# A change to a kernel

A Trainium2 kernel in raw Bass. Each change is traced through the code before it is run; then its result is given, and at the end why.

## The inputs

From the reference program:

~~~python
D_MODEL = 2048
BATCH = 1
SEQ = 256
DEPTH = 1
DEC_BATCH = 8
DEC_SEQ = 4
PAST_LEN = 1024
PAGE_SIZE = 128
GLA_HEADS = 4
GLA_DK = D_MODEL // 16
GLA_DV = D_MODEL // 8
GLA_GATE_RANK = 16
GLA_TAU = 16.0
GLA_CHUNK = 32
FOX_HEADS = 8
FOX_DH = D_MODEL // 16
Q_BLOCK = 128
N_GROUPS = 4
EXPERTS_PER_GROUP = 4
N_EXPERTS = N_GROUPS * EXPERTS_PER_GROUP
TOP_K_IN_GROUP = 2
D_EXPERT = D_MODEL // 4
RMS_EPS = 1e-6
GLA_KW = GLA_HEADS * GLA_DK
GLA_VW = GLA_HEADS * GLA_DV
FOX_W = FOX_HEADS * FOX_DH
IN_SPLIT = (GLA_KW, GLA_KW, GLA_VW, GLA_VW, GLA_GATE_RANK, FOX_W, FOX_W, FOX_W, FOX_HEADS, D_MODEL, D_MODEL)
D_IN = sum(IN_SPLIT)
kernel_name = 'hybrid_gla_fox_hmoe_step'
~~~

The reference program's inputs, by name, type and shape:

~~~text
x_prompt: float32 [1, 256, 2048]
x_sample: float32 [8, 4, 2048]
cache_k: float32 [1, 80, 128, 8, 128]
cache_v: float32 [1, 80, 128, 8, 128]
cache_logf: float32 [1, 80, 128, 8]
state_gla: float32 [1, 8, 4, 128, 256]
page_table: int32 [8, 8]
c_prompt: float32 [1, 2048]
c_sample: float32 [8, 2048]
w_ada: float32 [1, 2048, 12288]
b_ada: float32 [1, 12288]
g_norm1: float32 [1, 2048]
g_norm2: float32 [1, 2048]
g_final: float32 [2048]
w_in: float32 [1, 2048, 10264]
w_a2: float32 [1, 16, 512]
b_a: float32 [1, 512]
b_f: float32 [1, 8]
g_gla_norm: float32 [1, 256]
w_up_a: float32 [1, 1024, 2048]
w_up_b: float32 [1, 1024, 2048]
w_out: float32 [1, 2048, 2048]
w_grp: float32 [1, 2048, 4]
b_grp: float32 [1, 4]
w_exp: float32 [1, 2048, 16]
b_exp: float32 [1, 16]
w_gate_e: float32 [1, 16, 2048, 512]
w_up_e: float32 [1, 16, 2048, 512]
w_down_e: float32 [1, 16, 512, 2048]
~~~

## The kernel

This version passes the check below. Parts that the changes do not touch are left out, as marked.

~~~python
from contextlib import ExitStack
import concourse.bass as bass
from concourse import mybir
ALU = mybir.AluOpType
ACT = mybir.ActivationFunctionType
AX = mybir.AxisListType
F32 = mybir.dt.float32
I32 = mybir.dt.int32
P = 128
D = 2048
KT = D // P
TP = 256
DB, DT = 8, 4
TS = DB * DT
T = TP + TS
NC = 1 + DB
# ... lines 17 to 21 left out
NG, EG = 4, 4
NE = NG * EG
FE = D // 4
TT = 96
NT = T // TT
W = 64
NWIN = NE + (2 * T - NE) // W + 2
NROW = 2 * T + W
EPS = 1e-6
SCALE = float(P) ** -0.5
# ... lines 32 to 36 left out
COL_LRA = COL_QB - 16
COL_FB = COL_QB + 3 * 1024
COL_GA = COL_FB + 8
COL_GB = COL_GA + D
LEVELS = (64, 32, 16, 8, 4, 2, 1)
STEPS = {
# ... lines 43 to 49 stand in the diff
    "dve_step": (
# ... lines 51 to 57 stand in the diff
    return bass.ds(i, n)
def build(nc, io, out):
    with ExitStack() as ctx:
        made = {}
        def sem(name):
            if name not in made:
                made[name] = ctx.enter_context(nc.semaphore(name))
            return made[name]
        reached = {name: 0 for name in STEPS}
        def step(name):
            for engine, names in STEPS.items():
                if name in names:
                    return sem(engine), names.index(name) + 1
        def reach(name):
            s, n = step(name)
            engine = [e for e, names in STEPS.items() if name in names][0]
            assert n == reached[engine] + 1, name
            reached[engine] = n
            return s
# ... lines 77 to 80 left out
        hT = sb("hT", [P, KT, T])
        z = sb("z", [P, 48 * T])
        work2 = sb("work2", [P, 2976])
        ident = sb("ident", [P, P])
        ones = sb("ones", [P, P])
# ... lines 86 to 90 left out
        modT = sb("modT", [P, 6 * KT, NC])
        mod_a = sb("mod_a", [P, KT, NC])
        rstd = sb("rstd", [P, T])
        ms = sb("ms", [P, T])
        brow = sb("brow", [1, 20])
        bfc = sb("bfc", [H_B, 1])
        ptab = sb("ptab", [1, DB * NPG], I32)
        fT = sb("fT", [H_B, T])
        shifted = sb("shifted", [P, TS])
        wtab = sb("wtab", [1, 2 + NWIN], I32)
        eps_col = vcol[:, 150:151]
# ... lines 102 to 108 stand in the diff
        def slot(s):
            return ring[:, (s % SLOTS) * SLOT:(s % SLOTS + 1) * SLOT]
        def ztile(i, n=1):
            return z[:, i * T:(i + n) * T].rearrange("p (n t) -> p n t", t=T)
        qa, ka, va, ra = ztile(0, 4), ztile(4, 4), ztile(8, 8), ztile(16, 8)
        qb, kb, vb = ztile(24, 8), ztile(32, 8), ztile(40, 8)
# ... lines 115 to 122 left out
        xflat = xT[:, :, :].rearrange("p k t -> p (k t)")
        late = xflat[:, 0:2 * D].rearrange("p (n d) -> p n d", n=2)
        c_sig = hT[:, 0:8, :].rearrange("p k t -> p (k t)")[:, 0:D]
        cT = work2[:, 0:KT * 32].rearrange("p (k c) -> p k c", c=32)
        mod_row = work2[:, 512:512 + 3 * 512].rearrange("p (j n) -> p j n", j=3)
        w_small = work2[:, 2048:2048 + KT * 40].rearrange("p (k n) -> p k n", n=40)
        lraT = work2[0:16, 2688:2688 + T]
# ... lines 130 to 151 left out
        states = ((0, 4, xflat[:, 0:4 * 1024]), (4, 2, work2[:, 0:2 * 1024]), (6, 2, w4[:, 5912:5912 + 2 * 1024]))
        def state_of(b):
            first, _, o = states[(0, 0, 0, 0, 1, 1, 2, 2)[b]]
            return o[:, (b - first) * 1024:(b - first + 1) * 1024].rearrange("p (h v) -> p h v", h=H_A)
        stage = [work2[:, 2048 + i * T:2048 + (i + 1) * T] for i in range(3)]
# ... lines 157 to 165 left out
        kbS = work2[0:TS, 0:1024]
        vbS = work2[0:TS, 1024:2048]
        kT = wk.rearrange("p (g n e) -> p g n e", g=2, n=NPG)
        q4 = w3[:, 240:240 + 1024].rearrange("p (h b t) -> p h b t", h=H_B, b=4)
        pS = xflat[:, 0:2 * 1056].rearrange("p (g n) -> p g n", g=2)
        r_turn = z[:, 32 * T:32 * T + 2 * PAST].rearrange("p (g n) -> p g n", g=2)
        r_rep = xflat[:, 2112:2112 + 2 * PAST].rearrange("p (g n) -> p g n", g=2)
# ... lines 173 to 177 left out
        lf_in = work2[:, 512:1024].rearrange("p (b n h) -> p b n h", b=DB, h=H_B)
        lf_p = work2[:, 1024:1536].rearrange("p (h b n) -> p h b n", b=DB, h=H_B)
        lf_b = work2[:, 512:1024].rearrange("p (h b n) -> p h b n", b=DB, h=H_B)
        lf_p2, lf_b2 = (work2[:, o:o + 512].rearrange("p (a m) -> p a m", a=4) for o in (1024, 512))
        r_all = work2[:, 512:1024].rearrange("p (a n) -> p a n", a=4)
        after = rstd[:, 0:P]
        st_s = w3[:, 200:232]
        hflat = hT[:, :, :].rearrange("p k t -> p (k t)")
        def sig(g):
            return hflat[:, g % 2 * 8 * T:(g % 2 + 1) * 8 * T]
        hTok = z[0:TT, 0:NT * D].rearrange("p (c n) -> p c n", c=NT)
# ... lines 189 to 206 stand in the diff
        gf_row = z[:, 0:D]
        hg = z[0:W, D:2 * D]
        y_out = z[:, 2 * D:2 * D + D // 2]
        up_s = z[0:W, 5120:5632]
        sg = z[0:W, 5632:6144]
        hid = z[0:W, 12288:12800]
        hidT = z[:, 12800:12800 + 4 * W].rearrange("p (f t) -> p f t", f=4)
        hs = work2[:, 0:KT * W].rearrange("p (k t) -> p k t", t=W)
        y_a = ring[:, 0:3 * D].rearrange("p (c n) -> p c n", c=3)
        y_b = ring[:, 3 * D:6 * D].rearrange("p (c n) -> p c n", c=3)
        member = rt[:, 1000:1000 + NT * NE].rearrange("p (c e) -> p c e", c=NT)
        sq2 = z[:, 24 * T:(24 + KT) * T].rearrange("p (k t) -> p k t", t=T)
        V_G1, V_G2, V_GF, V_BA, V_GG = 96, 112, 128, 144, 148
        ADA, WIN, UP, WOUT = 2, 18, 42, 50
# ... lines 221 to 234 left out
        def used(n, turn):
            return sem(f"ring_free{n % SLOTS}"), turn + (freed(n) + 1)
# ... lines 237 to 240 left out
        def _(sp):
            sp.dma_start(c_in[0:1, :], io["c_prompt"]).then_inc(sem("c_loaded"), 16)
            sp.dma_start(c_in[1:NC, :], io["c_sample"]).then_inc(sem("c_loaded"), 16)
# ... lines 244 to 251 left out
            load(brow[:, 0:4], io["b_grp"])
            load(brow[:, 4:20], io["b_exp"])
# ... lines 254 to 275 left out
            for m in range(16):
                sp.wait_ge(sem(f"ring_free{m % 2}"), later_place(m) + 1)
                at = (COL_GA, COL_GB)[m // 8] + m % 8 * 256
                sp.dma_start(slot(m % 2).rearrange("p (k n) -> p k n", k=KT),
                             io["w_in"][0, :, at:at + 256].rearrange("(k p) n -> p k n", p=P)).then_inc(sem(f"ring_full{m % 2}"), 16)
# ... lines 281 to 287 left out
            def pages(b, s):
                name = ("cache_k", "cache_v")[s // 2]
                for n in range(4):
                    pg = sp.value_load(ptab[0:1, ds(b * NPG + (s % 2 * 4 + n), 1)], min_val=0, max_val=io["cache_k"].shape[1] - 1)
                    if n == 0:
                        if s == 2:
                            sp.wait_ge(*step("gla_scratch_free"))
                        sp.wait_ge(sem(f"ring_free{s}"), b + freed_for_pages(s))
                    sp.dma_start(slot(s)[:, n * 1024:(n + 1) * 1024],
                                 io[name][0, ds(pg, 1)].rearrange("a p h d -> (a p) (h d)")).then_inc(sem(f"kv_full{s}"), 16)
# ... lines 298 to 319 left out
            for n in range(1, 8):
                if n == 3:
                    gates_back(1)
                if n == 4:
                    sp.wait_ge(*step("work_free"))
# ... lines 325 to 336 left out
            def expert(e, turn):
                for n in range(6):
                    s = (MOE + n) % SLOTS
                    sp.wait_ge(sem(f"ring_free{s}"), turn + freed(MOE + n))
                    if n < 4:
                        src = io[("w_gate_e", "w_up_e")[n % 2]][0, ds(e, 1)].rearrange("a (p k) n -> p (a k n)", p=P)[:, n // 2 * SLOT:(n // 2 + 1) * SLOT]
                    else:
                        src = io["w_down_e"][0, ds(e, 1)].rearrange("a (p k) n -> p (a k n)", p=P)[:, (n - 4) * SLOT:(n - 3) * SLOT]
                    sp.dma_start(slot(s), src).then_inc(sem(f"ring_full{s}"), 16)
# ... lines 346 to 355 stand in the diff
                e = sp.value_load(wtab[0:1, ds(w + 3, 1)], min_val=0, max_val=NE - 1)
                expert(e, w + 1)
            sp.wait_ge(sem("y_all"), 1)
            y2 = y_rows.rearrange("(r h) n -> r (h n)", h=2)
            for c in range(3):
                n = P if c < 2 else TS
# ... lines 362 to 371 left out
        def _(pool):
            pool.memset(ident[:, :], 0.0)
            pool.memset(ones[:, :], 1.0)
# ... lines 375 to 381 left out
            pool.affine_select(out=ident[:, :], in_=ident[:, :], compare_op=ALU.not_equal, fill=1.0,
                               base=0, pattern=[[-1, P]], channel_multiplier=1).then_inc(sem("ident_ready"), 1)
            pool.affine_select(out=fox_mask[:, :], in_=fox_mask[:, :], compare_op=ALU.is_ge, fill=-BIG, base=0,
                               pattern=[[-1, P]], channel_multiplier=1)
            for h in range(4):
                m = new_mask[32 * h:32 * h + 32, :]
                pool.affine_select(out=m, in_=m, compare_op=ALU.is_ge, fill=BIG, base=0,
                                   pattern=[[-1, TS]], channel_multiplier=1)
                pool.drain()
                pool.affine_select(out=m.rearrange("p (b j) -> p b j", j=DT), in_=m.rearrange("p (b j) -> p b j", j=DT),
                                   compare_op=ALU.is_ge, fill=BIG, base=DT - 1,
                                   pattern=[[DT, DB], [0, DT]], channel_multiplier=-1)
                o = own_seq[32 * h:32 * h + 32, :]
                pool.affine_select(out=o, in_=o, compare_op=ALU.is_ge, fill=0.0, base=0,
                                   pattern=[[-DT, DB]], channel_multiplier=1)
                pool.drain()
                pool.affine_select(out=o, in_=o, compare_op=ALU.is_ge, fill=0.0, base=DT - 1,
                                   pattern=[[DT, DB]], channel_multiplier=-1)
                pool.drain()
            pool.iota(ramp[:, :], pattern=[[-1, 4]], base=4, channel_multiplier=0, allow_small_or_imprecise_dtypes=True)
# ... lines 402 to 404 left out
            pool.dma_start(x_kept, xflat).then_inc(sem("x_kept"), 16)
# ... lines 406 to 409 left out
            pool.affine_select(out=after, in_=ones[:, :], compare_op=ALU.is_gt, fill=0.0, base=0,
                               pattern=[[-1, P]], channel_multiplier=1).then_inc(sem("after_ready"), 1)
            with pool.Fori(0, 4) as i:
                for k in range(KT):
                    pool.wait_ge(sem(f"late_free{k % 2}"), i * 8 + (k // 2 + 1))
                    pool.dma_start(late[:, k % 2, :], io["w_ada"][0, k * P:(k + 1) * P, ds(i * D + 2 * D, D)]).then_inc(sem(f"late_full{k % 2}"), 16)
                    pg = pool.value_load(ptab[0:1, ds(i * 2 * NPG + k, 1)], min_val=0, max_val=io["cache_k"].shape[1] - 1)
                    pool.dma_start(lf_in[:, ds(i * 2 + k // NPG, 1), k % NPG, :].rearrange("p a h -> p (a h)"),
                                   io["cache_logf"][0, ds(pg, 1)].rearrange("a p h -> (a p) h")).then_inc(sem("lf_loaded"), 16)
# ... lines 419 to 421 left out
            for n, b in enumerate(LEVELS):
# ... lines 423 to 425 left out
                pool.affine_select(out=v, in_=v, compare_op=ALU.is_ge, fill=0.0, base=0,
                                   pattern=[[-2 * b, P // (2 * b)], [0, b]], channel_multiplier=1)
                pool.drain()
                pool.affine_select(out=v, in_=v, compare_op=ALU.is_ge, fill=0.0, base=b - 1,
                                   pattern=[[2 * b, P // (2 * b)], [0, b]], channel_multiplier=-1)
# ... lines 431 to 446 left out
            for first, n, o in states:
                pool.dma_start(out["gla_sample"][0, first:first + n].rearrange("b h k v -> k b h v"),
# ... lines 449 to 451 left out
            pool.wait_ge(*step("kv_tok_ready"))
# ... lines 453 to 468 left out
            r_heads = r_rows.rearrange("(m n) k -> m (n k)", n=NPG)
            for g in range(2):
                for j in range(DT):
                    pool.dma_start(r_rep[j:P:DT, g, :], r_heads[32 * g:32 * g + 32, :]).then_inc(sem(f"r_rep_full{g}"), 16)
            pool.wait_ge(*step("ob_ready"))
            pool.dma_start(xflat, x_kept).then_inc(sem("x_back"), 16)
# ... lines 475 to 499 stand in the diff
                pool.indirect_dma_start(hg, None, h_rows, bass.IndirectOffsetOnAxis(ap=take, axis=0)).then_inc(sem("hg_full"), 16)
            pool.wait_ge(sem("h_stored"), 16)
            pool.wait_ge(*step("list_ready"))
            gather(0)
            pool.wait_ge(sem("hs_turned"), 1)
            gather(1)
            windows = pool.value_load(wtab[0:1, 0:1], min_val=NE, max_val=NWIN - 2)
            with pool.Fori(0, windows) as it:
                pool.wait_ge(sem("hs_turned"), it + 2)
                gather(it + 2)
                pool.wait_ge(sem("y_copied"), it + 1)
                pool.tensor_copy(put, listed_i[:, ds(2 * it + 1, 1)])
                pool.drain()
                pool.indirect_dma_start(y_rows, bass.IndirectOffsetOnAxis(ap=put, axis=0), y_out, None).then_inc(sem("y_put"), 16)
                pool.wait_ge(sem("y_put"), 16 * it + 16)
# ... lines 515 to 520 left out
        def _(pe):
            def mm(o, lhsT, rhs, start, stop, free=False):
                return nc.tensor.matmul(o, lhsT, rhs, start=start, stop=stop, skip_group_check=free)
# ... lines 524 to 527 left out
            def tr(o, i):
                n = i.shape[0]
                return nc.tensor.transpose(o, i, ident[0:n, 0:n])
            pe.wait_ge(sem("ident_ready"), 1)
            pe.wait_ge(*step("c_silu"))
            for k in range(KT):
                last = tr(ps[:, 5, k * NC:(k + 1) * NC], c_in[0:NC, k * P:(k + 1) * P])
            last.then_inc(reach("c_turned"), 1)
            pe.wait_ge(sem("x_loaded"), 32)
            for k in range(KT):
                if k >= 4:
                    pe.wait_ge(sem("xT_copied"), k - 3)
                for c in range(2):
                    tr(ps[:, k % 4, c * P:(c + 1) * P], x_in[:, c, k * P:(k + 1) * P])
                tr(ps[:, k % 4, TP:T], x_in[0:TS, 2, k * P:(k + 1) * P]).then_inc(sem("xT_turned"), 1)
            pe.wait_ge(sem("xT_squared"), KT)
            pe.wait_ge(sem("consts_ready"), 1)
            for k in range(KT):
                last = mm(ps[:, 4, 0:T], ones[:, :], sq[:, k, :], k == 0, k == KT - 1)
            last.then_inc(reach("ss1_ready"), 1)
            pe.wait_ge(sem("small_loaded"), 16 * N_SMALL)
            tr(ps[:, 6, 0:96], bada_rows)
            tr(ps[:, 6, 96:150], vec_rows).then_inc(reach("vec_turned"), 1)
            pe.wait_ge(*step("cT_ready"))
            pe.wait_ge(sem("xT_copied"), KT)
            def turn(section, row, bank):
                pe.wait_ge(sem("mod_row_ready"), section + 1)
                for jt in range(4):
                    last = tr(ps[:, bank, jt * P:(jt + 1) * P], mod_row[:, row, jt * P:(jt + 1) * P])
# ... lines 557 to 762 left out
            pe.wait_ge(*step("f_ready"))
# ... lines 764 to 804 left out
            last.then_inc(reach("s_new_ready"), 1)
            pe.wait_ge(*step("s_new_copied"))
            pe.wait_ge(sem("gate_copied"), 32)
            def score(b):
                pe.wait_ge(sem("pt_copied"), b * 5 + 5)
                for g in range(2):
                    pe.wait_ge(sem("keys_turned"), b * 4 + (2 * g + 2))
                    pe.sem_inc(sem("keys_seen"), 1)
                    for part in range(4):
                        for a in range(4):
                            for c in range(4):
                                rows = slice(32 * a, 32 * a + 32)
# ... lines 817 to 831 left out
            def weigh_values(b):
                pe.wait_ge(sem("o_all_ready"), b + 2)
                pe.wait_ge(sem("pt_copied"), b * 5 + 10)
                for half in range(2):
                    pe.wait_ge(sem(f"kv_full{2 + half}"), b * 64 + 128)
# ... lines 837 to 842 left out
                    last.then_inc(sem(f"ring_free{2 + half}"), 1)
# ... lines 844 to 850 left out
            pe.wait_ge(*step("gla_scratch_free"))
# ... lines 852 to 855 left out
            def up_tiles(first, last_n):
                for n in range(first, last_n):
                    g, kind, t = n // 8, n // 4 % 2, n % 4
                    at = UP + 2 * g + kind
                    if t == 0:
                        pe.wait_ge(sem(f"ring_full{at % SLOTS}"), filled(at))
                    pe.wait_ge(sem("up_bank_free"), n + 1)
                    w = slot(at).rearrange("p (k n) -> p k n", k=8)
# ... lines 864 to 866 left out
                    if t == 3:
                        release("up_tile", n + 1, at)
# ... lines 869 to 873 left out
            for g in range(2):
                last = tr(ps[:, 5, g * P:(g + 1) * P], o_all[:, g, :])
            last.then_inc(reach("o_all_turned"), 1)
            pe.wait_ge(*step("ob_ready"))
            up_tiles(4, 32)
            pe.wait_ge(sem("merged"), 17)
            for n in range(KT):
# ... lines 881 to 891 left out
                for k in {8: range(5), KT - 1: range(KT - 5, KT)}.get(n, (n - 4,) if n > 8 else ()):
                    pe.wait_ge(sem("x2_squared"), k + 1)
                    if k == 0:
                        pe.wait_ge(sem("up_bank_free"), 40)
                    last = mm(ps[:, 7, 0:T], ones[:, :], sq2[:, k, :], k == 0, k == KT - 1)
            last.then_inc(reach("ss2_ready"), 1)
# ... lines 898 to 910 stand in the diff
                    n = 4 * c + q
                    if n >= 4:
                        pe.wait_ge(sem("htok_copied"), n - 3)
                    for m in range(4):
                        k = 4 * q + m
                        last = tr(ps[0:TT, 2 + n % 4, m * P:(m + 1) * P], hT[:, k, c * TT:(c + 1) * TT])
                    last.then_inc(sem("htok_turned"), 1)
            pe.wait_ge(*step("member_ready"))
            for c in range(NT):
                o = ps[0:TT, 6, c * NE:(c + 1) * NE]
                for m in range(c):
                    mm(o, ones[0:TT, 0:TT], member[:, m, :], m == 0, False)
                mm(o, before[:, :], member[:, c, :], c == 0, True)
# ... lines 924 to 930 stand in the diff
                    if n < 4:
                        pe.wait_ge(sem("htok_copied"), 9 + n)
                    else:
                        pe.wait_ge(sem("x2_turned_copied"), n - 3)
                    for m in range(4):
                        k = 4 * q + m
                        last = tr(ps[0:t, 2 + n % 4, m * P:(m + 1) * P], xT[:, k, c * P:c * P + t])
                    last.then_inc(sem("x2_turned"), 1)
            pe.wait_ge(sem("gate_spread"), 1)
            for n in range(8):
                if n < 4:
                    pe.wait_ge(sem("x2_turned_copied"), 9 + n)
                else:
                    pe.wait_ge(sem("gate_row_copied"), n - 3)
                for m in range(4):
                    k = 4 * (n % 4) + m
                    if n < 4:
                        last = tr(ps[:, 2 + n % 4, m * P:(m + 1) * P], modT[:, 5 * KT + k, 0:1].to_broadcast([P, P]))
                    else:
                        last = tr(ps[0:TS, 2 + n % 4, m * P:(m + 1) * P], gate_exp[:, k, :])
                last.then_inc(sem("gate_turned"), 1)
            pe.wait_ge(sem("gate_row_copied"), 8)
            def turn_rows():
                for k in range(KT):
                    last = tr(ps[:, 1 + k // 8, (k % 8) * W:(k % 8 + 1) * W], hg.rearrange("t (p k) -> t k p", k=KT)[:, k, :])
# ... lines 956 to 959 left out
            windows = pe.value_load(wtab[0:1, 0:1], min_val=NE, max_val=NWIN - 2)
            with pe.Fori(0, windows) as it:
                pe.wait_ge(sem("hs_ready"), it + 1)
                pe.wait_ge(sem("gate_up_read"), it + 1)
                for half in range(2):
                    for n in (2 * half, 2 * half + 1):
                        pe.wait_ge(sem(f"ring_full{(MOE + n) % SLOTS}"), it * 16 + filled(MOE + n))
                    for k in range(8):
                        for u in range(2):
                            n = 2 * half + u
                            w = slot(MOE + n).rearrange("p (k n) -> p k n", k=8)[:, k, :]
                            last = mm(ps[u * W:(u + 1) * W, 0, :], hs[:, half * 8 + k, :], w, half == 0 and k == 0, half == 1 and k == 7)
                            if k == 7:
                                last.then_inc(sem(f"ring_free{(MOE + n) % SLOTS}"), 1)
                pe.wait_ge(sem("hg_full"), it * 16 + 32)
                pe.sem_inc(sem("hg_seen"), 1)
                turn_rows()
                pe.wait_ge(sem("hid_ready"), it + 1)
                pe.sem_inc(sem("hid_seen"), 1)
                for f in range(4):
                    last = tr(ps[:, 3, f * W:(f + 1) * W], hid.rearrange("t (p f) -> t f p", f=4)[:, f, :])
                last.then_inc(sem("hid_turned"), 1)
                pe.wait_ge(sem("hidT_ready"), it + 1)
                pe.wait_ge(sem("y_bank_free"), it + 1)
                for half in range(2):
                    n = 4 + half
                    pe.wait_ge(sem(f"ring_full{(MOE + n) % SLOTS}"), it * 16 + filled(MOE + n))
                    w = slot(MOE + n).rearrange("p (k n) -> p k n", k=2)
                    for f in range(2):
                        for j in range(2):
                            for u in range(2):
                                at = u * 1024 + j * 512
# ... lines 992 to 995 left out
        def _(act):
            def f(o, i, func, **kw):
                return nc.scalar.activation(o, i, func, **kw)
# ... lines 999 to 1002 left out
            f(c_sig[0:NC, :], c_in[0:NC, :], ACT.Sigmoid).then_inc(reach("c_sig_ready"), 1)
# ... lines 1004 to 1007 left out
            f(ms[:, :], ms[:, :], ACT.Sqrt).then_inc(reach("root1_ready"), 1)
# ... lines 1009 to 1011 left out
            for k in range(KT):
                act.wait_ge(sem("h1_scaled"), k + 1)
                f(hT[:, k, 0:TP], hT[:, k, 0:TP], ACT.Identity, bias=modT[:, k, 0:1]).then_inc(sem("h1_shifted"), 1)
            def win_round(i):
                for n in range(1, 12, 2):
                    act.wait_ge(sem("win_tile"), i * 12 + (n + 1))
                    f(z[:, ds(i * (12 * T) + n * T, T)], ps[:, n % 6, 0:T], ACT.Copy).then_inc(sem("win_bank_free1"), 1)
# ... lines 1019 to 1033 left out
            f(buf[0], buf[0], ACT.Exp, scale=-1.0).then_inc(reach("za_exp"), 1)
            keep_gates(0, 1, 2, 3)
            act.wait_ge(sem("zf_abs"), 1)
            f(ms[0:H_B, :], ms[0:H_B, :], ACT.Exp, scale=-1.0).then_inc(reach("zf_exp"), 1)
# ... lines 1038 to 1052 left out
            f(buf[2], buf[2], ACT.Exp)
            f(buf[3], buf[3], ACT.Exp)
            f(decay, decay, ACT.Exp).then_inc(reach("decay_exp"), 1)
# ... lines 1056 to 1065 left out
            for h in range(H_B):
# ... lines 1067 to 1069 left out
                for q in range(2):
                    lo, n = q * P, P * (q + 1)
                    last = f(prob[:, h % 2, lo:lo + n], ps[:, 1 + h % 2, lo:lo + n], ACT.Exp,
# ... lines 1073 to 1076 left out
            def sample_sequence(b):
                for g in range(2):
                    act.wait_ge(sem("s_max"), b * 2 + (g + 1))
                    f(pE[:, g, PAST:PAST + TS], pS[:, g, PAST:PAST + TS], ACT.Exp, scale=-1.0, bias=st_s[:, 4 * g:4 * g + 1],
                      accum_out=st_s[:, 28 + g:29 + g]).then_inc(sem("s_prob"), 1)
                    f(pE[:, g, 0:PAST].rearrange("p (n a i) -> p a n i", n=NPG, a=4), pS[:, g, 0:PAST].rearrange("p (a n i) -> p a n i", n=NPG, a=4),
                      ACT.Exp, scale=-1.0, bias=st_s[:, 4 * g:4 * g + 1], accum_out=st_s[:, 24 + g:25 + g]).then_inc(sem("s_prob"), 1)
# ... lines 1084 to 1096 left out
            act.dma_start(wrt[:, :, 0:4], io["w_grp"][0].rearrange("(k p) n -> p k n", p=P)).then_inc(sem("router_loaded"), 16)
            act.dma_start(wrt[:, :, 4:20], io["w_exp"][0].rearrange("(k p) n -> p k n", p=P)).then_inc(sem("router_loaded"), 16)
            for k in range(KT):
                act.wait_ge(sem("x2_ready"), k + 1)
                f(sq2[:, k, :], xT[:, k, :], ACT.Square).then_inc(sem("x2_squared"), 1)
            act.wait_ge(*step("ms2_ready"))
            f(ms[:, :], ms[:, :], ACT.Sqrt).then_inc(reach("root2_ready"), 1)
            for k in range(KT):
# ... lines 1105 to 1116 stand in the diff
                f(x2tok[0:t, n // 4, (n % 4) * 512:(n % 4 + 1) * 512], ps[0:t, 2 + n % 4, :], ACT.Copy).then_inc(sem("x2_turned_copied"), 1)
            for n in range(8):
                act.wait_ge(sem("gate_turned"), n + 1)
                o, t = (gate_p, P) if n < 4 else (gate_s, TS)
                f(o[:, (n % 4) * 512:(n % 4 + 1) * 512], ps[0:t, 2 + n % 4, :], ACT.Copy).then_inc(sem("gate_row_copied"), 1)
            def copy_rows(n):
                act.wait_ge(sem("hs_turned"), n)
                for a in range(2):
                    last = f(hs[:, 8 * a:8 * a + 8, :], ps[:, 1 + a, :].rearrange("p (k t) -> p k t", t=W), ACT.Copy)
                last.then_inc(sem("hs_ready"), 1)
            copy_rows(1)
            f(work2[0:1, 2900:2901], work2[0:1, 2900:2901], ACT.Sigmoid)
            act.wait_ge(*step("table_ready"))
            windows = act.value_load(wtab[0:1, 0:1], min_val=NE, max_val=NWIN - 2)
            with act.Fori(0, windows) as it:
                act.wait_ge(*used(MOE + 2, it))
                act.wait_ge(*used(MOE + 3, it))
                f(sg, ps[0:W, 0, :], ACT.Sigmoid).then_inc(sem("sg_ready"), 1)
                copy_rows(it + 2)
# ... lines 1136 to 1142 left out
        def _(v):
            def tt(o, a, b, op):
                return nc.vector.tensor_tensor(o, a, b, op)
            def tsc(o, a, s1, s2, op0, op1=None):
                return nc.vector.tensor_scalar(o, a, s1, s2, op0) if op1 is None else nc.vector.tensor_scalar(o, a, s1, s2, op0, op1)
            def stt(o, a, s, b, op0, op1):
                return nc.vector.scalar_tensor_tensor(out=o, in0=a, scalar=s, in1=b, op0=op0, op1=op1)
            def copy(o, a):
                return nc.vector.tensor_copy(o, a)
# ... lines 1152 to 1158 left out
            tt(c_in[0:NC, :], c_in[0:NC, :], c_sig[0:NC, :], ALU.mult).then_inc(reach("c_silu"), 1)
# ... lines 1160 to 1162 left out
            copy(cT[:, :, 0:NC], ps[:, 5, 0:KT * NC].rearrange("p (k c) -> p k c", c=NC)).then_inc(reach("cT_ready"), 1)
# ... lines 1164 to 1167 left out
            tsc(ms[:, :], ps[:, 4, 0:T], 1.0 / D, EPS, ALU.mult, ALU.add).then_inc(reach("ms1_ready"), 1)
            v.wait_ge(*step("root1_ready"))
            nc.vector.reciprocal(rstd[:, :], ms[:, :])
# ... lines 1171 to 1173 left out
            def add_bias(section, bank):
                v.wait_ge(sem("mod_turned"), section + 1)
                at = section * KT
                at = slice(at, at + KT) if isinstance(section, int) else ds(at, KT)
# ... lines 1178 to 1184 left out
            def modulate(tag, shift, scale, gain):
# ... lines 1186 to 1197 left out
                for k in range(KT):
                    stt(hT[:, k, 0:TP], xT[:, k, 0:TP], mod_a[:, k, 0:1], rstd[:, 0:TP], ALU.mult, ALU.mult).then_inc(sem(f"{tag}_scaled"), 1)
            modulate("h1", 0, KT, V_G1)
            def win_round(i):
                for n in range(0, 12, 2):
                    v.wait_ge(sem("win_tile"), i * 12 + (n + 1))
                    copy(z[:, ds(i * (12 * T) + n * T, T)], ps[:, n % 6, 0:T]).then_inc(sem("win_bank_free0"), 1)
# ... lines 1205 to 1256 left out
            tsc(r_all, ps[:, 5, :].rearrange("p (a n) -> p a n", a=4), -1.0, None, ALU.mult).then_inc(reach("past_ready"), 1)
# ... lines 1258 to 1366 left out
            def mask_keys(b):
                tsc(kms[b % 2], ktS, own_seq[0:TS, b:b + 1], None, ALU.mult).then_inc(sem("km_ready"), 1)
# ... lines 1369 to 1415 left out
            v.sem_inc(reach("kv_tok_ready"), 1)
            v.wait_ge(sem("gla_prompt_stored"), 16)
            v.sem_inc(reach("gla_scratch_free"), 1)
# ... lines 1419 to 1427 left out
            v.sem_inc(reach("f_ready"), 1)
# ... lines 1429 to 1458 left out
            def turn_keys(b, first=0, last=4, again=True):
                for n in range(first, last):
                    g, half = n // 2, n % 2
                    if g == 0:
                        v.wait_ge(sem(f"kv_full{half}"), b * 64 + 64)
                    if again:
                        v.wait_ge(sem("s_scored"), b * 2 + (g - 1))
                    nc.vector.transpose(kT[:, g, 4 * half:4 * half + 4], slot(half).rearrange("p (n g e) -> p n g e", n=4, g=2)[:, :, g]).then_inc(sem("keys_turned"), 1)
                    if g == 1:
                        v.wait_ge(sem("keys_turned"), b * 4 + (n + 1))
                        v.sem_inc(sem(f"ring_free{half}"), 1)
            v.wait_ge(sem("oa_final"), 1)
            turn_keys(0, 0, 1, False)
            v.wait_ge(*step("s_new_ready"))
# ... lines 1473 to 1478 left out
            v.sem_inc(reach("s_new_copied"), 1)
# ... lines 1480 to 1519 left out
            v.wait_ge(*step("o_all_turned"))
            copy(obT[:, :, TP:T].rearrange("p (g c) t -> p g c t", g=2), ps[:, 5, 0:2 * P].rearrange("p (g c t) -> p g c t", g=2, c=4))
            v.drain()
            v.sem_inc(reach("ob_ready"), 1)
            v.sem_inc(reach("work_free"), 1)
# ... lines 1525 to 1535 left out
            def gated_add(k, bank, gate):
                stt(xT[:, k, 0:TP], ps[:, bank, 0:TP], modT[:, gate + k, 0:1], xT[:, k, 0:TP], ALU.mult, ALU.add)
                tt(shifted[:, :].rearrange("p (b t) -> p b t", t=DT), ps[:, bank, TP:T].rearrange("p (b t) -> p b t", t=DT),
                   modT[:, gate + k, 1:NC].unsqueeze(2).to_broadcast([P, DB, DT]), ALU.mult)
# ... lines 1540 to 1547 left out
            v.wait_ge(*step("ss2_ready"))
            tsc(ms[:, :], ps[:, 7, 0:T], 1.0 / D, EPS, ALU.mult, ALU.add).then_inc(reach("ms2_ready"), 1)
            v.wait_ge(*step("root2_ready"))
            nc.vector.reciprocal(rstd[:, :], ms[:, :])
            v.drain()
            modulate("h2", 3 * KT, 4 * KT, V_G2)
            lg = rt[:, 340:400].rearrange("p (c n) -> p c n", c=NT)
            oh = rt[:, 0:12].rearrange("p (c n) -> p c n", c=NT)
            prod = rt[:, 120:168].rearrange("p (c g j) -> p c g j", c=NT, g=NG)
            gx = rt[:, 400:412].rearrange("p (c n) -> p c n", c=NT)
            e2 = rt[:, 420:423]
            mx = rt[:, 430:433]
            gw = rt[:, 440:443]
            t4 = rt[:, 450:462].rearrange("p (c n) -> p c n", c=NT)
            ein = rt[:, 470:482].rearrange("p (c n) -> p c n", c=NT)
            oh1 = rt[:, 490:502].rearrange("p (c n) -> p c n", c=NT)
            oh2 = rt[:, 510:522].rearrange("p (c n) -> p c n", c=NT)
            m1, m2, w1 = rt[:, 530:533], rt[:, 540:543], rt[:, 550:553]
            def spread(a):
                return a.unsqueeze(2).to_broadcast([TT, NT, 4])
            def red(o, i, op):
                return nc.vector.tensor_reduce(o, i, AX.X, op)
            def first_max(o, i, m):
                red(m, i, ALU.max)
                v.drain()
                tt(o, i, spread(m), ALU.is_equal)
                v.drain()
                tt(o, o, ramp[0:TT, :].unsqueeze(1).to_broadcast([TT, NT, 4]), ALU.mult)
                v.drain()
                red(mx, o, ALU.max)
                v.drain()
                tt(o, ramp[0:TT, :].unsqueeze(1).to_broadcast([TT, NT, 4]), spread(mx), ALU.is_equal)
# ... lines 1580 to 1591 stand in the diff
            tt(gx, gl, spread(m1), ALU.subtract).then_inc(sem("rt_shifted"), 1)
            tt(prod, lg[:, :, 4:20].rearrange("p c (g j) -> p c g j", g=NG), oh.unsqueeze(3).to_broadcast([TT, NT, NG, EG]), ALU.mult)
            v.drain()
            red(ein, prod.rearrange("p c g j -> p c j g"), ALU.add)
            v.drain()
            first_max(oh1, ein, m1)
            stt(t4, oh1, -BIG, ein, ALU.mult, ALU.add)
            v.drain()
            first_max(oh2, t4, m2)
            tt(e2, m2, m1, ALU.subtract).then_inc(sem("rt_shifted"), 1)
            tt(t4, oh1, oh2, ALU.add)
            v.drain()
            outer(member.rearrange("p c (g j) -> p c g j", g=NG), oh, t4)
            v.drain()
            v.sem_inc(reach("member_ready"), 1)
# ... lines 1607 to 1619 stand in the diff
            tsc(nw, size, float(W), 1.0, ALU.is_gt, ALU.add)
            for n in range(2, (T - 1) // W + 1):
                v.drain()
                stt(nw, size, float(n * W), nw, ALU.is_gt, ALU.add)
                stt(turn, rank, float(n * W), turn, ALU.is_ge, ALU.add)
            v.drain()
            nc.vector.tensor_tensor_scan(upto, ones[0:TT, 0:NE], nw, 0.0, ALU.mult, ALU.add)
# ... lines 1627 to 1650 stand in the diff
            v.drain()
            red(rt[0:1, 0:NWIN], rrow, ALU.add)
            copy(wtab[:, 0:1], upto[0:1, NE - 1:NE])
            tsc(wtab[:, 1:2], upto[0:1, NE - 1:NE], -1.0, None, ALU.add)
            v.drain()
# ... lines 1656 to 1668 stand in the diff
            with v.Fori(0, windows) as it:
                v.wait_ge(*used(MOE + 3, it))
                copy(up_s, ps[W:2 * W, 0, :])
                v.wait_ge(sem("sg_ready"), it + 1)
# ... lines 1673 to 1679 stand in the diff
                v.wait_ge(*used(MOE + 4, it))
                v.wait_ge(*used(MOE + 5, it))
                copy(y_out.rearrange("p (a n) -> p a n", a=2), ps[:, 4:6, :])
                v.drain()
                v.sem_inc(sem("y_bank_free"), 1)
                v.sem_inc(sem("y_copied"), 1)
            v.wait_ge(sem("gf_loaded"), 16)
            def finish(c):
# ... lines 1688 to 1691 left out
                stt(y_a[0:n, c, :], y_a[0:n, c, :], tok_rs[0:n, c:c + 1], gf_row[0:n, :], ALU.mult, ALU.mult).then_inc(sem("out_ready"), 1)
# ... lines 1693 to 1706 left out
_OUTS = [("y_prompt", (1, TP, D)), ("y_sample", (DB, DT, D)), ("k_prompt", (1, 1, TP, H_B, P)), ("v_prompt", (1, 1, TP, H_B, P)),
         ("logf_prompt", (1, 1, TP, H_B)), ("gla_prompt", (1, 1, H_A, P, DV)), ("k_sample", (1, DB, DT, H_B, P)),
         ("v_sample", (1, DB, DT, H_B, P)), ("logf_sample", (1, DB, DT, H_B)), ("gla_sample", (1, DB, H_A, P, DV))]
def kernel(**inputs):
# ... lines 1711 to 1716 left out
    for name in _INS:
        a = _np.ascontiguousarray(inputs[name])
        arrays[f"in_{name}_dram"] = a
        io[name] = nc.dram_tensor(f"in_{name}_dram", a.shape, _mybir.dt.from_np(a.dtype), kind="ExternalInput").ap()
    for name, shape in _OUTS:
        out[name] = nc.dram_tensor(f"out_{name}_dram", shape, _mybir.dt.float32, kind="ExternalOutput").ap()
# ... lines 1723 to 1725 left out
~~~

## The check

Each version is built for the chip and then run in the instruction-level simulator with its race detector on. The run must end, and the outputs must be finite and agree with the reference within bounds. A version can fail by a data race, a semaphore race, a deadlock, NaN or inf, wrong values, a read of memory that it has not written, or a refusal by the build. The simulator fills memory that was never written with NaN and refuses most reads of bytes that still belong to an earlier tile. The race detector takes semaphore waits and drains, with what follows from them, as order. Queue order serves between TensorE's matmuls and transposes, except in the row-tile case below; on another engine it does not order a compute instruction's write after an earlier compute instruction's read, whatever the distance. It also counts as data races, when nothing orders them, two engines on one PSUM bank and 32-partition quadrant, reads included; two matmuls from different row tiles of one tiling mode into one bank and quadrant; and two Pool instructions in which different Q7 cores both read or both write the same 16 partitions, the cores being counted from each operand's start partition. A wait on an engine's compute instruction covers its earlier compute instructions. Most reads of SBUF or PSUM bytes last written under another tensor's name are refused, padding included.

## Change 1, to the kernel above

~~~diff
--- before.py
+++ after.py
@@ -43,7 +43,7 @@
     "pe_step": (
         "c_turned ss1_ready vec_turned lra_fb_ready za_ready past_summed va_turned kt_turned state1_ready "
         "oa_ready update2_ready os_own_ready os_state_ready os_turned ss_a_ready lf_turned "
-        "s_new_ready o_all_turned ss2_ready logits_ready rank_ready").split(),
+        "s_new_ready o_all_turned ss2_ready raw_logits logits_ready rank_ready lists_summed").split(),
     "act_step": (
         "c_sig_ready root1_ready za_exp zf_exp q_scaled decay_exp oa_squared root_a_ready "
         "ra_sig root2_ready").split(),
@@ -51,7 +51,7 @@
         "c_silu cT_ready ms1_ready lra_copied za_read forgets_ready logf_ready past_ready va_copied decay_rel "
         "decayed_ready kt_copied state1_copied oa_copied gla_prompt_ready update2_used os_summed "
         "gla_sample_ready os_turned_copied ms_a_ready rs_a_ready rs_a_inverted "
-        "kv_tok_ready gla_scratch_free f_ready s_new_copied ob_ready work_free ms2_ready member_ready pos_ready "
+        "kv_tok_ready gla_scratch_free f_ready s_new_copied ob_ready work_free ms2_ready logits_copied member_ready pos_ready "
         "table_ready list_ready").split(),
 }
 def ds(i, n):
@@ -102,7 +102,6 @@
         h_rows = nc.dram_tensor("h_rows", [T, D], F32).ap()
         x_kept = nc.dram_tensor("x_kept", [P, KT * T], F32).ap()
         gates_kept = nc.dram_tensor("gates_kept", [P, 2 * KT * T], F32).ap()
-        entries = nc.dram_tensor("entries", [W * NWIN, 4], F32).ap()
         r_rows = nc.dram_tensor("r_rows", [DB * H_B * NPG, PAGE], F32).ap()
         y_rows = nc.dram_tensor("y_rows", [2 * NROW, D // 2], F32).ap()
         ps = ctx.enter_context(nc.psum_tensor("ps", [P, 8, 512], F32))
@@ -189,18 +188,23 @@
         x2tok = z[:, 3 * D:6 * D].rearrange("p (c n) -> p c n", c=3)
         iota_pos = z[:, 13312:13312 + T]
         before = z[0:TT, 13600:13600 + TT]
-        blank = z[0:W, 13696:13696 + 4 * NWIN].rearrange("p (w n) -> p w n", n=4)
-        rt = work2[0:TT, 1024:2300]
+        slot_no = z[0:TT, 13696:13696 + 2 * W]
+        in_slot = z[0:TT, 12288:12288 + NT * 2 * 2 * W].rearrange("p (i j) -> p i j", j=2 * W)
+        rt_all = work2[:, 1024:2300]
+        rt = rt_all[0:TT]
+        logits = rt_all[0:20, 900:900 + T]
         rrow = work2[0:1, 2300:2300 + NE * NWIN].rearrange("p (w e) -> p w e", e=NE)
         wrt = work2[:, 2480:2480 + KT * 20].rearrange("p (k n) -> p k n", n=20)
-        entry = work2[0:TT, 2800:2800 + NT * 8].rearrange("p (c s n) -> p c s n", c=NT, s=2)
-        pos_i = work2[0:TT, 2840:2840 + 2 * NT].bitcast(I32)
+        entry = work2[0:TT, 2800:2800 + NT * 6].rearrange("p (i n) -> p i n", n=3)
+        spare_row, half_row = work2[:, 2830:2831], work2[:, 2831:2832]
+        listing = work2[0:TT, 512:512 + NT * 2 * NWIN * 3].rearrange("p (i w n) -> p i w n", w=NWIN, n=3)
         gate_p = hflat[:, 0:D]
         gate_s = hflat[0:TS, D:2 * D]
-        listed = xflat[:, 0:4 * NWIN]
-        listed_i = xflat[:, 128:128 + 2 * NWIN].bitcast(I32)
-        take = xflat[0:W, 192:193].bitcast(I32)
-        put = xflat[:, 193:194].bitcast(I32)
+        weight = ms[:, 0:NWIN]
+        dest = ms[:, 32:32 + NWIN]
+        listed_i = rstd[:, 0:2 * NWIN].bitcast(I32)
+        take = rstd[0:W, 64:65].bitcast(I32)
+        put = rstd[:, 65:66].bitcast(I32)
         tok_ss = xflat[:, 200:203]
         tok_rs = xflat[:, 204:207]
         gate_exp = work2[:, 0:KT * TS].rearrange("p (k t) -> p k t", t=TS)
@@ -346,10 +350,6 @@
             expert(0, 0)
             sp.wait_ge(sem("h_stored"), 16)
             sp.dma_start(gf_row, io["g_final"].rearrange("(a n) -> a n", a=1).to_broadcast([P, D])).then_inc(sem("gf_loaded"), 16)
-            sp.wait_ge(sem("x2_turned_copied"), 12)
-            sp.wait_ge(sem("entries_put"), 6 * 16)
-            for half in range(2):
-                sp.dma_start(listed[half * W:(half + 1) * W, :], entries.rearrange("(p w) n -> p (w n)", p=W)).then_inc(sem("listed"), 16)
             sp.wait_ge(*step("table_ready"))
             last_turn = sp.value_load(wtab[0:1, 1:2], min_val=NE - 1, max_val=NWIN - 3)
             with sp.Fori(0, last_turn) as w:
@@ -475,25 +475,19 @@
             pool.iota(iota_pos[:, :], pattern=[[1, T]], base=0, channel_multiplier=0, allow_small_or_imprecise_dtypes=True)
             pool.affine_select(out=before, in_=ones[0:TT, 0:TT], compare_op=ALU.is_gt, fill=0.0, base=0,
                                pattern=[[1, TT]], channel_multiplier=-1)
-            for s in range(4):
-                pool.iota(entry[:, :, :, s], pattern=[[TT if s == 0 else 2 * TT, NT], [0 if s == 0 else 2 * T, 2]], base=1 if s == 3 else 0,
-                          channel_multiplier=1 if s == 0 else 2, allow_small_or_imprecise_dtypes=True)
-            pool.memset(blank, 0.0)
-            pool.drain()
-            for s in (2, 3):
-                pool.iota(blank[:, :, s], pattern=[[0, NWIN]], base=4 * T + (s - 2), channel_multiplier=2, allow_small_or_imprecise_dtypes=True)
+            for n, step_n, slot_n in ((0, TT, 0), (2, 2 * TT, 2 * T)):
+                pool.iota(entry.rearrange("p (c s) n -> p c s n", s=2)[:, :, :, n], pattern=[[step_n, NT], [slot_n, 2]], base=0 if n == 0 else -4 * T,
+                          channel_multiplier=1 if n == 0 else 2, allow_small_or_imprecise_dtypes=True)
+            pool.iota(slot_no, pattern=[[0, 2], [1, W]], base=0, channel_multiplier=0, allow_small_or_imprecise_dtypes=True)
+            for half in range(2):
+                pool.drain()
+                rows = slice(half * W, (half + 1) * W)
+                pool.iota(spare_row[rows, :], pattern=[[0, 1]], base=0, channel_multiplier=2, allow_small_or_imprecise_dtypes=True)
+                pool.memset(half_row[rows, :], 4.0 * T + half)
             pool.drain()
             pool.sem_inc(sem("route_consts_ready"), 1)
-            pool.wait_ge(sem("route_consts_ready"), 1)
-            pool.dma_start(entries.rearrange("(p w) n -> p w n", p=W), blank).then_inc(sem("entries_cleared"), 16)
             pool.wait_ge(sem("htok_copied"), 12)
             pool.dma_start(h_rows.rearrange("(c p) n -> p c n", p=TT), hTok).then_inc(sem("h_stored"), 16)
-            pool.wait_ge(sem("entries_cleared"), 16)
-            pool.wait_ge(*step("pos_ready"))
-            for c in range(NT):
-                for s in range(2):
-                    pool.indirect_dma_start(entries, bass.IndirectOffsetOnAxis(ap=pos_i[:, 2 * c + s:2 * c + s + 1], axis=0),
-                                            entry[:, c, s, :], None).then_inc(sem("entries_put"), 16)
             def gather(w):
                 pool.tensor_copy(take, listed_i[0:W, ds(2 * w, 1)])
                 pool.drain()
@@ -898,13 +892,14 @@
             pe.wait_ge(sem("up_bank_free"), 32 + 16 + 8)
             pe.wait_ge(sem("h2_ready"), 1)
             pe.wait_ge(sem("router_loaded"), 32)
+            for k in range(KT):
+                pe.wait_ge(sem("h2_shifted"), k + 1)
+                mm(ps[0:20, 1, 0:T], wrt[:, k, :], hT[:, k, :], k == 0, False)
+            last = mm(ps[0:20, 1, 0:T], brow[:, :], ones[0:1, 0:1].to_broadcast([1, T]), False, True)
+            last.then_inc(reach("raw_logits"), 1)
+            pe.wait_ge(*step("logits_copied"))
             for c in range(NT):
-                o = ps[0:TT, 1, c * 20:(c + 1) * 20]
-                for k in range(KT):
-                    if c == 0:
-                        pe.wait_ge(sem("h2_shifted"), k + 1)
-                    mm(o, hT[:, k, c * TT:(c + 1) * TT], wrt[:, k, :], k == 0, False)
-                last = mm(o, ones[0:1, 0:TT], brow[:, :], False, True)
+                last = tr(ps[0:TT, 0, c * 20:(c + 1) * 20], logits[:, c * TT:(c + 1) * TT])
             last.then_inc(reach("logits_ready"), 1)
             for c in range(NT):
                 for q in range(4):
@@ -924,7 +919,14 @@
             for m in range(NT):
                 last = mm(ps[0:TT, 6, 3 * NE:4 * NE], ones[0:TT, 0:TT], member[:, m, :], m == 0, m == NT - 1)
             last.then_inc(reach("rank_ready"), 1)
+            def list_rows():
+                pe.wait_ge(*step("pos_ready"))
+                for i in range(2 * NT):
+                    last = mm(ps[:, 7, 0:3 * NWIN], in_slot[:, i, :], listing[:, i].rearrange("p w n -> p (w n)"), i == 0, i == 2 * NT - 1)
+                last.then_inc(reach("lists_summed"), 1)
             for c in range(3):
+                if c == 2:
+                    list_rows()
                 t = P if c < 2 else TS
                 for q in range(4):
                     n = 4 * c + q
@@ -1105,12 +1107,12 @@
                 act.wait_ge(sem("h2_scaled"), k + 1)
                 f(hT[:, k, 0:TP], hT[:, k, 0:TP], ACT.Identity, bias=modT[:, 48 + k, 0:1]).then_inc(sem("h2_shifted"), 1)
             for n in range(12):
+                if n in (6, 9):
+                    e = rt[:, 400:412] if n == 6 else rt[:, 420:423]
+                    act.wait_ge(sem("rt_shifted"), n // 3 - 1)
+                    f(e, e, ACT.Exp).then_inc(sem("rt_exp"), 1)
                 act.wait_ge(sem("htok_turned"), n + 1)
                 f(hTok[:, n // 4, (n % 4) * 512:(n % 4 + 1) * 512], ps[0:TT, 2 + n % 4, :], ACT.Copy).then_inc(sem("htok_copied"), 1)
-            act.wait_ge(sem("rt_shifted"), 1)
-            f(rt[:, 400:412], rt[:, 400:412], ACT.Exp).then_inc(sem("rt_exp"), 1)
-            act.wait_ge(sem("rt_shifted"), 2)
-            f(rt[:, 420:423], rt[:, 420:423], ACT.Exp).then_inc(sem("rt_exp"), 1)
             for n in range(12):
                 t = P if n < 8 else TS
                 act.wait_ge(sem("x2_turned"), n + 1)
@@ -1580,12 +1582,11 @@
                 v.drain()
             def outer(o, group, inner):
                 return tt(o, group.unsqueeze(3).to_broadcast([TT, NT, NG, EG]), inner.unsqueeze(2).to_broadcast([TT, NT, NG, EG]), ALU.mult)
-            copy(gate_exp.rearrange("p k (b t) -> p k b t", t=DT), modT[:, 5 * KT:6 * KT, 1:NC].unsqueeze(3).to_broadcast([P, KT, DB, DT]))
-            v.drain()
-            v.sem_inc(sem("gate_spread"), 1)
+            v.wait_ge(*step("raw_logits"))
+            copy(logits, ps[0:20, 1, 0:T]).then_inc(reach("logits_copied"), 1)
             v.wait_ge(sem("route_consts_ready"), 1)
             v.wait_ge(*step("logits_ready"))
-            copy(lg, ps[0:TT, 1, 0:60].rearrange("p (c n) -> p c n", c=NT))
+            copy(lg, ps[0:TT, 0, 0:60].rearrange("p (c n) -> p c n", c=NT))
             v.drain()
             gl = lg[:, :, 0:4]
             first_max(oh, gl, m1)
@@ -1607,13 +1608,24 @@
             chosen = rt[:, 600:696].rearrange("p (c s e) -> p c s e", c=NT, s=2)
             outer(chosen[:, :, 0, :].rearrange("p c (g j) -> p c g j", g=NG), oh, oh1)
             outer(chosen[:, :, 1, :].rearrange("p c (g j) -> p c g j", g=NG), oh, oh2)
+            copy(gate_exp.rearrange("p k (b t) -> p k b t", t=DT), modT[:, 5 * KT:6 * KT, 1:NC].unsqueeze(3).to_broadcast([P, KT, DB, DT]))
+            v.drain()
+            v.sem_inc(sem("gate_spread"), 1)
             v.wait_ge(*step("rank_ready"))
             size, nw, upto, first = (rt[:, 700 + NE * n:700 + NE * (n + 1)] for n in range(4))
             rank = ps[0:TT, 6, 0:NT * NE].rearrange("p (c e) -> p c e", c=NT)
             turn = rt[:, 780:828].rearrange("p (c e) -> p c e", c=NT)
-            row = rt[:, 830:878].rearrange("p (c e) -> p c e", c=NT)
+            within = rt[:, 830:878].rearrange("p (c e) -> p c e", c=NT)
             picked = rt[:, 880:976].rearrange("p (c s e) -> p c s e", c=NT, s=2)
-            pos = rt[:, 980:986].rearrange("p (c s) -> p c s", c=NT)
+            at_turn, at_slot = (rt[:, o:o + 6] for o in (980, 990))
+            in_turn = rt[:, 1050:1050 + 6 * NWIN].rearrange("p (i w) -> p i w", w=NWIN)
+            sums = ps[:, 7, 0:3 * NWIN].rearrange("p (w n) -> p w n", n=3)
+            spare = rt_all[:, 200:200 + NWIN]
+            def pick(o, per_expert):
+                tt(picked, chosen, per_expert.unsqueeze(2).to_broadcast([TT, NT, 2, NE]), ALU.mult)
+                v.drain()
+                red(o.rearrange("p (c s) -> p c s", s=2), picked, ALU.add)
+                v.drain()
             copy(size, ps[0:TT, 6, 3 * NE:4 * NE])
             tsc(turn, rank, float(W), None, ALU.is_ge)
             v.drain()
@@ -1627,24 +1639,27 @@
             v.drain()
             tt(first, upto, nw, ALU.subtract)
             v.drain()
-            stt(row, rank, float(NWIN), first.unsqueeze(1).to_broadcast([TT, NT, NE]), ALU.mult, ALU.add)
-            v.drain()
-            stt(row, turn, 1.0 - W * NWIN, row, ALU.mult, ALU.add)
-            v.drain()
-            tt(picked, chosen, row.unsqueeze(2).to_broadcast([TT, NT, 2, NE]), ALU.mult)
-            v.drain()
-            red(pos, picked, ALU.add)
+            stt(within, turn, -float(W), rank, ALU.mult, ALU.add)
+            tt(turn, turn, first.unsqueeze(1).to_broadcast([TT, NT, NE]), ALU.add)
+            v.drain()
+            pick(at_slot, within)
+            tt(in_slot, slot_no.unsqueeze(1).to_broadcast([TT, 6, 2 * W]), at_slot.unsqueeze(2).to_broadcast([TT, 6, 2 * W]), ALU.is_equal)
+            pick(at_turn, turn)
+            tt(in_turn, iota_pos[0:TT, 0:NWIN].unsqueeze(1).to_broadcast([TT, 6, NWIN]), at_turn.unsqueeze(2).to_broadcast([TT, 6, NWIN]), ALU.is_equal)
             v.wait_ge(sem("rt_exp"), 2)
             red(gw, gx, ALU.add)
             tsc(w1, e2, 1.0, None, ALU.add)
             v.drain()
-            copy(pos_i, pos.rearrange("p c s -> p (c s)"))
             tt(w1, w1, gw, ALU.mult)
             v.drain()
             nc.vector.reciprocal(w1, w1)
             v.drain()
-            copy(entry[:, :, 0, 1], w1)
-            tt(entry[:, :, 1, 1], e2, w1, ALU.mult)
+            by_slot = entry.rearrange("p (c s) n -> p c s n", s=2)
+            copy(by_slot[:, :, 0, 1], w1)
+            tt(by_slot[:, :, 1, 1], e2, w1, ALU.mult)
+            v.drain()
+            for n in range(3):
+                tt(listing[:, :, :, n], in_turn, entry[:, :, n:n + 1].to_broadcast([TT, 6, NWIN]), ALU.mult)
             v.drain()
             v.sem_inc(reach("pos_ready"), 1)
             tt(rrow, iota_pos[0:1, 0:NWIN].unsqueeze(2).to_broadcast([1, NWIN, NE]), first[0:1, :].unsqueeze(1).to_broadcast([1, NWIN, NE]), ALU.is_ge)
@@ -1656,13 +1671,15 @@
             tsc(wtab[:, 2:2 + NWIN], rt[0:1, 0:NWIN], -1.0, None, ALU.add)
             v.drain()
             v.sem_inc(reach("table_ready"), 1)
-            v.wait_ge(sem("listed"), 32)
-            at = listed.rearrange("p (w n) -> p w n", n=4)
+            v.wait_ge(*step("lists_summed"))
             at_i = listed_i.rearrange("p (w n) -> p w n", n=2)
-            copy(at_i[:, :, 0], at[:, :, 0])
-            for half in range(2):
-                rows = slice(half * W, (half + 1) * W)
-                copy(at_i[rows, :, 1], at[rows, :, 2 + half])
+            tsc(spare, sums[:, :, 2], 0.0, spare_row, ALU.is_equal, ALU.mult)
+            copy(at_i[:, :, 0], sums[:, :, 0])
+            copy(weight, sums[:, :, 1])
+            v.drain()
+            stt(dest, sums[:, :, 2], half_row, spare, ALU.add, ALU.add)
+            v.drain()
+            copy(at_i[:, :, 1], dest)
             v.drain()
             v.sem_inc(reach("list_ready"), 1)
             windows = v.value_load(wtab[0:1, 0:1], min_val=NE, max_val=NWIN - 2)
@@ -1673,7 +1690,7 @@
                 tt(sg, sg, ps[0:W, 0, :], ALU.mult)
                 v.drain()
                 v.sem_inc(sem("gate_up_read"), 1)
-                stt(hid, sg, listed[0:W, ds(4 * it + 1, 1)], up_s, ALU.mult, ALU.mult).then_inc(sem("hid_ready"), 1)
+                stt(hid, sg, weight[0:W, ds(it, 1)], up_s, ALU.mult, ALU.mult).then_inc(sem("hid_ready"), 1)
                 v.wait_ge(sem("hid_turned"), it + 1)
                 copy(hidT, ps[:, 3, 0:4 * W].rearrange("p (f t) -> p f t", f=4)).then_inc(sem("hidT_ready"), 1)
                 v.wait_ge(sem("y_out_free"), it + 1)
~~~

### Trace

**Step 1. The hunks, in order.**
- Step lists: `raw_logits` and `lists_summed` join `pe_step`; `logits_copied` joins `dve_step`.
- The DRAM buffer `entries` goes.
- New views: `slot_no` z 13696:13824, `in_slot` z 12288:13056, `logits` work2 rows 0:20 columns 1924:2212, `entry` 2800:2818, `spare_row` and `half_row` at 2830 and 2831, `listing` 512:980. `weight`/`dest` lie in `ms`; `listed_i`/`take`/`put` lie in `rstd`.
- SP loses the list load, with its waits on `x2_turned_copied` and `entries_put`.
- Pool: new iotas; the clearing DMA and the scatters go.
- PE: logits are computed transposed into bank 1, then turned into bank 0; `list_rows` sums into bank 7.
- ACT: the two Exps move into the `hTok` loop at n = 6 and 9.
- DVE: logits copy, later `gate_exp`, new position arithmetic, `listing`, and list extraction from bank 7.
- The window loop reads `weight`.

**Step 2. Sizes and step order.** NWIN = 16 + 560//64 + 2 = 26 and T = 288. `in_slot` takes 6·128 = 768 columns, `listing` 6·78 = 468, and one bank-7 row 78 fp32, under 512. z ends at 48·288 = 13824, exactly where `slot_no` ends. PE reaches `raw_logits, logits_ready, rank_ready, lists_summed` in list order. DVE reaches `logits_copied, member_ready, pos_ready, table_ready, list_ready` in list order. The assert in `reach` holds.

**Step 3. Pool constants.** Could two cores meet on one partition group? The iotas for `entry` and `slot_no` start at partition 0. Each half begins with `pool.drain()`, so the rows starting at 64 come after everything starting at 0. The final drain precedes `route_consts_ready`, which DVE awaits before touching `entry`, `spare_row` or `iota_pos`.

Values: column 2 of `entry` is 2·token + 576·s − 1152, at most 574 + 576 − 1152 = −2. It is never 0, so 0 marks an empty slot. A filled slot gives 2·token + 576·s + half. An empty one gives 1152 + 2p + half, at most 1279, inside the 1280 rows of `y_rows`. The arithmetic is right.

**Step 4. Logits.** Output `ps[0:20, 1, 0:T]` has lhsT [128, 20] and rhs [128, 288], followed by a K = 1 bias matmul with a broadcast moving row. One group, `start` on k = 0 only. DVE awaits `raw_logits` before reading bank 1; PE awaits `logits_copied` before `tr` into bank 0, with `ident[0:20, 0:20]`. Is bank 0 free? `pe.wait_ge(sem("up_bank_free"), 32 + 16 + 8)` comes earlier; that count fits 8 initial credits plus all 48 tiles, though the credit line is left out.

`logits` shares columns with `picked`, `member` and `in_turn`. DVE writes those only after `logits_ready`, by which time PE has read `logits`.

**Step 5. Can the moved Exps deadlock?** At n = 6, 6//3 − 1 = 1; at n = 9, 2. DVE makes both `rt_shifted` increments after `logits_ready` and `route_consts_ready`, needing nothing from `hTok`. PE may stall on `htok_copied`, but `logits_ready` is already given. `gate_spread` now comes before DVE's wait on `rank_ready`, and PE wants it only after the x2 turns. `list_rows` runs at c = 2, after `rank_ready`, so `pos_ready` can arrive. No cycle.

**Step 6. The position arithmetic on DVE.** After `tsc(turn, rank, float(W), None, ALU.is_ge)` and a drain, the loop runs n = 2, 3, 4, each trip opening with `v.drain()`. Then the scan, a drain, `tt(first, upto, nw, ALU.subtract)` and a drain. Next come two neighbours:

`stt(within, turn, -float(W), rank, ALU.mult, ALU.add)`
`tt(turn, turn, first.unsqueeze(1)..., ALU.add)`

The first reads `turn`, work2 columns 1804:1852 on 96 partitions. The second overwrites the same columns. Does anything stand between them? No drain, no wait and no increment; the next line is `v.drain()`, after both. They are separate instructions, so this is not one in-place operation.

Does DVE queue order close it? The check says queue order does not order a write after an earlier read outside TensorE, whatever the distance. The Trainium skill's Vector page describes a start-to-start gap between held operations, but warns it is not a data-visibility fence and that unheld operations start earlier. The check's rule therefore stands: an unordered read and write of `turn`.

**Step 7. Is the same pattern tolerated nearby?** In `first_max` every rewrite of `o` or `mx` follows a drain. The replaced code had a drain between `stt(row, rank, ...)` and `stt(row, turn, ...)`, and never rewrote `turn` after reading it. In `pick`, the second write of `picked` follows the drain after `red`. No printed counterexample shows this pattern passing.

**Step 8. Later DVE lines.** `in_slot` and `in_turn` read `at_slot` and `at_turn` after the drains ending `pick`. The `w1` chain has a drain at each dependency. `by_slot` is drained before `listing`, and `listing` before `pos_ready`. In the extraction, `spare` is drained before `dest`, and `dest` before the integer copy.

**Step 9. Reused storage.** `hs` (work2 0:1024) covers `listing`. ACT writes it after `hs_turned`, which follows `list_ready`, itself after `lists_summed`; the PE reads are done. `hid` and `hidT` cover `in_slot`, but DVE writes them after the same wait. `rstd` was last used by DVE in `modulate`, and `ms` in the `reciprocal` before it, as far as printed, with many drains since; the omitted lines of `modulate` cannot be judged. Bank 7 was read for `ms2_ready` long before, and PE passes `h2_ready` since. The removed SP waits protected only `entries` and `listed` in `xflat`, which nothing uses now.

**Step 10. Weighing.** One fault remains: the write to `turn` straight after its read as an operand of `within`. Both instructions are unconditional, and no schedule puts a drain between them. The values would probably be right, so nothing else is expected to fail before it; the race detector should report it. The forecast is a data race on `turn`.

Verdict before the run: it fails with a data race (chance of passing: 8 in 100).

### Result

The version passed the check.

## Why change 1 passed

A near version failed with a data race:

~~~text
RaceCondition: Serialization hazard (Pool instruction with Q7 core 4 writing SBUF partitions 64-79 then Pool instruction with Q7 core 0 writing SBUF partitions 64-79): the earlier instruction is Pool instruction #229 and engine Pool is only synchronized with Pool instructions through #215 when the current instruction issues; two Q7 cores both reading, or both writing, the same 16 SBUF partitions at the same time can corrupt data and hang the Pool engine (seen on trn2 hardware). Make the Pool engine wait for the earlier instruction's completion before it issues the current one.
Earlier instruction:
[cut]
~~~

From that version to this one:

~~~diff
--- before.py
+++ after.py
@@ -481,4 +481,5 @@
             pool.iota(slot_no, pattern=[[0, 2], [1, W]], base=0, channel_multiplier=0, allow_small_or_imprecise_dtypes=True)
             for half in range(2):
+                pool.drain()
                 rows = slice(half * W, (half + 1) * W)
                 pool.iota(spare_row[rows, :], pattern=[[0, 1]], base=0, channel_multiplier=2, allow_small_or_imprecise_dtypes=True)
~~~

The riskiest addition closed by a line is the Pool loop that fills `spare_row` and `half_row`. On the second trip `rows` is 64:128, so the operand starts at partition 64 and Q7 core 0 writes partitions 64-79. The iotas into `entry` and `slot_no` start at partition 0 and cover 96 partitions, so there core 4 writes 64-79. Two cores writing the same 16 partitions at once is the hazard that the check and the message state.

The added `pool.drain()` at the head of each trip orders the second half behind all of these. In the near version it was absent, and the message shows core 4 then core 0 on 64-79, with Pool synchronized only through #215 while the earlier write is #229. The pair is not named. The earlier one is a write from partition 0 issued before the loop: the `slot_no` iota, the last of the writes there that reach past partition 64. The later one is a write of half 1, most likely the `iota` into `spare_row`, which comes first. Half 0 covers only 64 partitions, cores 0 to 3, so it cannot supply core 4.

The feared DVE pair on `turn` stands in the passing version and was not reported. No printed line orders it. The printed result does not explain why, and the pass settles nothing about the chip.

The trace in hindsight. Step 6 decided wrongly. It quoted `stt(within, turn, -float(W), rank, ALU.mult, ALU.add)` followed by `tt(turn, turn, first.unsqueeze(1)..., ALU.add)`, found no drain, and took the check's sentence on writes after reads as a certain report. The description of the pair is correct: same columns, same engine, no drain. The run shows that the detector did not report it, so step 10's near-certainty was unfounded. Nothing printed shows which rule spares the pair, so the printed code gave no line that would have corrected the forecast; step 7's lack of a passing counterexample was weak support.

Step 3 asked the right question about Pool cores and closed it rightly with the drain, but did not work out the cores: core 4 from start 0, core 0 from start 64. The recounts in steps 2, 3 and 5 hold.

To carry over. When Pool writes are split into halves that start at partition 64, count the Q7 cores from each operand's start and look for a drain, or a wait by Pool for its completion, after any earlier start-0 write that reaches past partition 64.
